# A change to a kernel

A Trainium2 kernel in raw Bass. Each change is traced through the code before it is run; then its result is given, and at the end why.

## The inputs

From the reference program:

~~~python
D_MODEL = 1024
BATCH = 1
SEQ = 512
DEPTH = 4
DEC_BATCH = 8
DEC_SEQ = 1
PAST_LEN = 4096
PAGE_SIZE = 128
N_MIXERS = 3
N_SCONV_LAYERS = (DEPTH + 2) // 3
N_RWKV_LAYERS = (DEPTH + 1) // 3
N_GLA_LAYERS = DEPTH // 3
CONV_W = 3
RMS_EPS = 1e-6
N_MOD = 6
RWKV_HEAD = 64
RWKV_HEADS = D_MODEL // RWKV_HEAD
RWKV_DECAY_LORA = 64
RWKV_A_LORA = 64
RWKV_GATE_LORA = 128
RWKV_GN_EPS = 64e-5
GLA_HEADS = 4
GLA_DK_TOTAL = D_MODEL // 2
GLA_DV_TOTAL = D_MODEL
GLA_DK = GLA_DK_TOTAL // GLA_HEADS
GLA_DV = GLA_DV_TOTAL // GLA_HEADS
GLA_GATE_RANK = 16
GLA_GATE_NORMALIZER = 16.0
GLA_CHUNK = 64
D_FF = ((8 * D_MODEL // 3 + 127) // 128) * 128
kernel_name = 'hybrid_sconv_rwkv7_gla_convffn_adaln_step'
~~~

The reference program's inputs, by name, type and shape:

~~~text
x_prompt: float32 [1, 512, 1024]
x_sample: float32 [8, 1, 1024]
state_conv_a: float32 [2, 8, 2, 1024]
state_shift_b: float32 [1, 8, 1024]
state_wkv_b: float32 [1, 8, 16, 64, 64]
state_gla_c: float32 [1, 8, 4, 128, 256]
state_conv_ffn: float32 [4, 8, 2, 2816]
c_prompt: float32 [1, 1024]
c_sample: float32 [8, 1024]
ada_w: float32 [4, 1024, 6144]
ada_b: float32 [4, 6144]
norm_g: float32 [4, 4, 1024]
sconv_w_in: float32 [2, 1024, 3072]
sconv_conv_w: float32 [2, 3, 1024]
sconv_w_out: float32 [2, 1024, 1024]
rwkv_mu: float32 [1, 6, 1024]
rwkv_w_rkv: float32 [1, 3, 1024, 1024]
rwkv_w0: float32 [1, 1024]
rwkv_w1: float32 [1, 1024, 64]
rwkv_w2: float32 [1, 64, 1024]
rwkv_a0: float32 [1, 1024]
rwkv_a1: float32 [1, 1024, 64]
rwkv_a2: float32 [1, 64, 1024]
rwkv_g1: float32 [1, 1024, 128]
rwkv_g2: float32 [1, 128, 1024]
rwkv_k_k: float32 [1, 1024]
rwkv_k_a: float32 [1, 1024]
rwkv_r_k: float32 [1, 16, 64]
rwkv_lnx_w: float32 [1, 1024]
rwkv_lnx_b: float32 [1, 1024]
rwkv_w_o: float32 [1, 1024, 1024]
gla_w_in: float32 [1, 1024, 3072]
gla_wa1: float32 [1, 1024, 16]
gla_wa2: float32 [1, 16, 512]
gla_ba: float32 [1, 512]
gla_onorm_g: float32 [1, 256]
gla_w_o: float32 [1, 1024, 1024]
ffn_w_up: float32 [4, 1024, 5632]
ffn_conv_w: float32 [4, 3, 2816]
ffn_conv_b: float32 [4, 2816]
ffn_w_down: float32 [4, 2816, 1024]
~~~

## The kernel

This version passes the check below. Parts that the changes do not touch are left out, as marked.

~~~python
import math
from contextlib import ExitStack
import concourse.bass as bass
from concourse import mybir
F32 = mybir.dt.float32
F32R = mybir.dt.float32r
ALU = mybir.AluOpType
ACT = mybir.ActivationFunctionType
AX = mybir.AxisListType
P = 128
D = 1024
TP = 512
NS = 8
# ... lines 14 to 49 left out
def trunk_kernel(nc, A, O, depth):
    ctx = ExitStack()
    with ctx:
# ... lines 53 to 217 left out
        bank = [ctx.enter_context(nc.psum_tensor(f"bank{i}", [P, 512], F32)) for i in range(8)]
# ... lines 219 to 235 left out
        tile_free = [sem(f"tile_free{i}") for i in range(2)]
# ... lines 237 to 288 left out
        gsq_done, gss_mm, gon_std, gon_done = sem("gsq_done"), sem("gss_mm"), sem("gon_std"), sem("gon_done")
# ... lines 290 to 314 left out
        rk_ready, bonus_mm, g_mm, gated, yhi_done, xy_ready = (sem("rk_ready"), sem("bonus_mm"), sem("g_mm"),
                                                               sem("gated"), sem("yhi_done"), sem("xy_ready"))
# ... lines 317 to 349 left out
        count = dict(blk=0, tile=0, unit=0, ada=GT, norm=0, split=0)
# ... lines 351 to 360 left out
        pre = 0
        for l in range(depth):
            mixer = l % 3
            norm("pre", l, mod=mod_m, group=2 * l, pre=pre, post=post, full=mixer == 1, half=2 * l + 1)
            count["split"] += 1
            pre += 1
            if mixer == 0:
                phase("sconv", l, KT // 2, 6, 6, 2, 6, pre=pre)
            elif mixer == 1:
                phase("rproj", l, 1, 28, 28, 0, GT, pre=pre)
                phase("rwkv", l, 0, 0, 0, 0, 0)
            else:
                phase("gproj", l, 1, 26, 26, 0, GT, pre=pre)
                phase("gla", l, 0, 0, 0, 0, 0)
            hid_x = mixer == 0
            phase("out", l, KT // 2, 2, 2, 0, 0, pre=pre,
                  x=((hid_hi, hid_lo, hid_ready, count["unit"] - KT), (u_hi, u_lo, xy_ready, 0),
                     (go_hi, go_lo, xy_ready, KT))[mixer],
                  proj=proj if hid_x else proj_b)
            norm("post", l, mod=mod_m, sub=1, post=post, proj=proj if hid_x else proj_b, half=2 * l + 2)
            post += 1
            norm("pre", l, mod=mod_f, group=2 * l + 1, pre=pre, post=post, full=False, half=2 * l + 2)
            count["split"] += 1
            pre += 1
            phase("up", l, FT // 2, 4, 4, 2, 0, pre=pre, up_unit=l * FT)
            phase("down", l, KT // 2, 6, 2, 0, 6 if l + 1 < depth else 0, proj=proj)
            norm("post", l, mod=mod_f, sub=3, post=post, proj=proj, half=2 * l + 3)
            post += 1
        NBLK, NUNIT = count["blk"], count["unit"]
        for p in plan:
            p["last"] = p["kind"] == "down" and p["l"] == depth - 1
        def tile_in(p, j):
            return p["tile"] // 2 + 3 + j // 2
        def halves(x, z):
# ... lines 395 to 401 stand in the diff
            return 2 <= h < HALVES
        def pair_of(p, slot):
            pair = slot + (KT // 2 if in_norms(p["ada"] // GT) else 0)
            return pair if pair < GT // 2 else None
        def raw_turn(h, pair):
            return pair if h == 1 else GT // 2 + (h - 2) * 9 + (pair - 3 if pair else 0)
        def ahead_of(h):
            return ahead["down" if h % 2 else 2 if h == 6 else 0]
        def prep_banks(k):
            i = 4 + 2 * (k % 2)
            return bank[i], bank[i + 1]
        def ada_group(p):
            return p["ada"] // GT
        block = ctx.enter_context(nc.Block())
        @block.sync
        def _(sp):
            for t in range(4):
                sp.dma_start(x_rows[:, t, :], A["x_prompt"][0, t * P:(t + 1) * P, :]).then_inc(rows_loaded, 16)
            def load_block(n, s, src, c0=0):
                sp.wait_ge(lo_done, n + 1)
                nk = src.shape[1]
                m = src.shape[2]
                sp.dma_start(w_raw[:, s, 0:nk, c0:c0 + m], src).then_inc(w_loaded[s], 16)
            def ada_columns(h, i):
                src = A["ada_w"][h // 2].rearrange("(k p) c -> p k c", p=P)
                c0 = (h % 2) * GT * P + i // KT * ADA_W
                return src[:, i % KT, c0:c0 + ADA_W]
            def load_ada_pair(h, pair):
# ... lines 430 to 449 left out
            for p in plan:
# ... lines 451 to 537 left out
                elif p["kind"] == "up":
                    w = A["ffn_w_up"][l].rearrange("(k p) c -> p k c", p=P)
                    st = A["state_conv_ffn"][l].rearrange("b r c -> (b r) c")
                    with sp.Fori(0, p["iters"]) as it:
# ... lines 542 to 585 left out
        def _(pool):
# ... lines 587 to 635 left out
            def low(n, s):
                pool.wait_ge(hi_done, n + 1)
                pool.tensor_tensor(w_lo[:, s, :, :], w_raw[:, s, :, :], w_hi[:, s, :, :].bitcast(F32),
                                   ALU.subtract).then_inc(lo_done, 1)
            def tails(q, e, ready):
                pool.wait_ge(ready, q + 1)
# ... lines 642 to 644 left out
            low(0, 0)
            for p in plan:
                n0, q0 = p["blk"], p["unit"]
                last = p["last"]
                if p["kind"] == "post" and n0 < NBLK or p["kind"] == "pre" and p["pre"] == 0:
                    low(n0 + 1, 1)
                elif p["kind"] == "sconv":
                    def conv_tile(it, e, ahead):
                        n, k = n0 + 6 * it + 3 * e, 3 * e
                        low(n + 2, k % 2)
                        low(n + 3, (k + 1) % 2)
                        tails(q0 + 2 * it + e, e, gate_ready)
                        if ahead:
                            low(n + 4, k % 2)
                    with pool.Fori(0, p["iters"] - 1) as it:
                        conv_tile(it, 0, True)
                        conv_tile(it, 1, True)
                    conv_tile(p["iters"] - 1, 0, True)
                    conv_tile(p["iters"] - 1, 1, False)
                elif p["kind"] == "rproj":
# ... lines 665 to 678 left out
                    low(n0 + 4, 0)
                    for i in range(2):
                        nb = n0 + 4 + KT * i
                        with pool.Fori(0, KT // 2) as it:
                            for e in range(2):
                                low(nb + 2 * it + e + 1, (e + 1) % 2)
                    def key_product(k):
                        pool.wait_ge(knorm_done, k + 2)
                        pool.wait_ge(kk_ready, k + 2)
                        pool.tensor_tensor(rw_k[:, k, :], rw_k[:, k, :], p_f[k % 2][:, :], ALU.mult).then_inc(keys_ready, 1)
                    for b in range(1, KT):
                        low(n0 + 20 + b, b % 2)
                        if b == KT - 2:
                            key_product(0)
                            key_product(1)
                    for k in range(2, KT):
                        key_product(k)
                elif p["kind"] == "gproj":
                    def level_args(lvl):
                        if lvl == 0:
                            pool.wait_ge(gargs_ready, G_SUM)
                        elif 2 <= lvl < NL - 1:
                            pool.wait_ge(glevel_mm, 2 * lvl)
                        elif lvl == NL - 1:
                            pool.wait_ge(g_turned, NGC)
                        z = G_LEVELS[lvl]
                        e0, e1 = halves(g_ex[2 if lvl == NL - 1 else lvl % 2][:, :, :], z)
                        G0, G1 = halves(g_G[:, :, :], z)
                        ref = G0[:, :, :, z - 1:z].to_broadcast([P, GH, TP // (2 * z), z])
                        pool.tensor_tensor(e1, G1, ref, ALU.subtract)
                        pool.tensor_tensor(e0, ref, G0, ALU.subtract).then_inc(g_pool_done, 1)
                    for b in range(2, 2 + GT):
                        low(n0 + b, b % 2)
                        lvl = {11: 0, 12: 1, 14: 2, 15: 3, 16: 4, 17: 5, 18: 6}.get(b)
                        if lvl is not None:
# ... lines 714 to 719 stand in the diff
                            pool.wait_ge(go_copied, 2 * c + g + 1)
                            ks, ts = slice(4 * g, 4 * g + 4), slice(c * GC, (c + 1) * GC)
                            pool.tensor_tensor(g_og[:, ks, ts], g_og[:, ks, ts], g_o[:, ks, ts], ALU.mult)\
                                .then_inc(g_pool_done, 1)
                    pool.wait_ge(go_copied, 2 * NGC + 1)
                    pool.tensor_tensor(g_og[:, :, TP:T], g_og[:, :, TP:T], g_o[:, :, TP:T], ALU.mult)\
                        .then_inc(g_pool_done, 1)
                    for k in range(KT):
                        pool.wait_ge(yhi_done, KT + k + 1)
                        pool.tensor_tensor(go_lo[:, k, :], prod[:, k % 2, :], go_hi[:, k, :].bitcast(F32),
                                           ALU.subtract).then_inc(xy_ready, 1)
                elif p["kind"] == "rwkv":
                    def masked(w, q, g, lvl):
                        if lvl:
                            pool.wait_ge(t1_mm, 10 * w + 2 * lvl + g - 1)
                        else:
                            pool.wait_ge(mmt_ready, 12 * w + g + 1)
                        m = head_up[:, lvl + 1, :].unsqueeze(1).to_broadcast([P, 2, HD])
                        pool.tensor_tensor(ct[:, 2 * g:2 * g + 2, :], sc[q][:, 2 * g:2 * g + 2, HD:2 * HD], m,
                                           ALU.mult).then_inc(ct_ready, 1)
                    with pool.Fori(0, NCH) as c:
                        for q in range(2):
                            for lvl in range(len(LEVELS)):
                                for g in range(2):
                                    masked(2 * c + q, q, g, lvl)
                    pool.wait_ge(bd_ready, 2 * NCH)
                    for k in range(KT):
                        pool.tensor_tensor(rw_r[:, k, :], rw_r[:, k, :], rw_k[:, k, :], ALU.mult).then_inc(rk_ready, 1)
                    for k in range(KT):
                        if k == 7:
                            low(n0, n0 % 2)
                        pool.wait_ge(yhi_done, k + 1)
# ... lines 752 to 758 stand in the diff
                    def hidden_tile(it, e, ahead):
                        tails(q0 + 2 * it + e, e, gate_ready)
                        low(n0 + 4 * it + 2 * e + 2, 0)
                        if ahead:
                            low(n0 + 4 * it + 2 * e + 3, 1)
                    with pool.Fori(0, p["iters"] - 1) as it:
                        hidden_tile(it, 0, True)
                        hidden_tile(it, 1, True)
                    hidden_tile(p["iters"] - 1, 0, True)
                    hidden_tile(p["iters"] - 1, 1, False)
                elif p["kind"] == "down":
                    iters = p["iters"] - last
                    if iters:
                        with pool.Fori(0, iters) as it:
                            for k in range(6):
                                low(n0 + 6 * it + k + 1, (k + 1) % 2)
                    if last:
                        for k in range(5):
                            low(n0 + 6 * iters + k + 1, (k + 1) % 2)
        @block.scalar
        def _(act):
            act.dma_start(c_rows[0:1, :], A["c_prompt"]).then_inc(rows_loaded, 16)
            act.dma_start(c_rows[1:NSEQ, :], A["c_sample"]).then_inc(rows_loaded, 16)
            act.dma_start(xs_rows[:, :], A["x_sample"].rearrange("b o d -> (b o) d")).then_inc(rows_loaded, 16)
            for g, r, k, ap in pieces:
                act.dma_start(vec_rows[r:r + k, g, :], ap).then_inc(vecs_loaded, 16)
            act.wait_ge(rows_loaded, 16 * NLOADS)
# ... lines 786 to 792 left out
            def high(n, s):
                act.wait_ge(w_loaded[s], 16 * half_of(n) + 16)
                act.wait_ge(block_done, n + 1)
                act.activation(w_hi[:, s, :, :], w_raw[:, s, :, :], ACT.Copy).then_inc(hi_done, 1)
# ... lines 797 to 825 left out
            high(0, 0)
# ... lines 827 to 843 left out
            for p in plan:
                l, n0, q0, t0 = p["l"], p["blk"], p["unit"], p["tile"]
                last = p["last"]
                if p["kind"] == "pre":
                    i = p["pre"]
# ... lines 849 to 857 left out
                    else:
                        half_of = lambda _n: n0 // 2
                        high(n0 + 1, 1)
                    for k in range(KT):
# ... lines 862 to 871 left out
                        if KT * p["split"] + k >= 2:
                            act.wait_ge(u_ready, KT * p["split"] + k - 1)
# ... lines 874 to 877 left out
                elif p["kind"] == "post":
                    act.wait_ge(ss_done, p["post"] + 1)
                    root()
                    if n0 < NBLK:
                        half_of = lambda _n: n0 // 2
                        high(n0 + 1, 1)
                elif p["kind"] == "sconv":
                    j = l // 3
                    def conv_tile(it, e, ahead):
# ... lines 887 to 892 left out
                        evacuate(None, k % 2, n, csb[:, e, :]).then_inc(tile_free[k % 2], 1)
                        for i in range(2, 4 + ahead):
                            half_of = lambda _n, i=i: n0 // 2 + 3 * it + (k + i) // 2
                            high(n + i, (k + i) % 2)
# ... lines 897 to 905 left out
                        conv_tile(it, 1, it < p["iters"] - 1)
                elif p["kind"] == "rproj":
# ... lines 908 to 925 left out
                    def rank_tile(s, dst):
                        act.wait_ge(block_done, n0 + 2 + s + 3)
                        act.activation(dst[:, 0:HALF], tile_ps[s][0][:, 0:HALF], ACT.Copy)
                        act.activation(dst[:, HALF:T], tile_ps[s][1][:, 0:HALF], ACT.Copy).then_inc(tile_free[s], 2)
# ... lines 930 to 968 left out
                    def prepare(b):
                        if b == 0:
                            act.wait_ge(block_done, n0 + 20 + 2)
                            for e in range(2):
                                act.wait_ge(tile_free[e], t0 // 2 + 10 + 1)
# ... lines 974 to 992 left out
                    for i, dst_slab in enumerate((rw_r, rw_k, rw_v)):
# ... lines 994 to 998 left out
                        for b in range(KT):
                            n, e = nb + b, b % 2
                            if not (i == 2 and b == KT - 1 or i == 0 and b == 0):
                                half_of = lambda _n: (n + 1) // 2
                                high(n + 1, (e + 1) % 2)
                            if i == 2:
                                prepare(b)
                            evacuate(None, e, n, dst_slab[:, b, :]).then_inc(tile_free[e], 1)
# ... lines 1007 to 1012 left out
                elif p["kind"] == "gproj":
                    def gate_rank(n, s):
                        act.wait_ge(block_done, n + 3)
                        act.activation(t_ga[:, s, 0:HALF], tile_ps[s][0][0:8, 0:HALF], ACT.Copy)
                        act.activation(t_ga[:, s, HALF:T], tile_ps[s][1][0:8, 0:HALF], ACT.Copy)\
                           .then_inc(tile_free[s], 1)
# ... lines 1019 to 1021 left out
                    high(n0 + 2, 0)
# ... lines 1023 to 1060 left out
                    for b in range(2, 2 + GT):
                        n, j = n0 + b, b - 2
                        if b < GT + 1:
                            half_of = lambda _n: (n + 1) // 2
                            high(n + 1, (b + 1) % 2)
                        if 3 <= b < 7:
                            gate_head(b - 3)
                        elif b == 7:
                            softplus()
                        elif b == 8:
                            decays()
                        elif b == 9:
                            tail_decays()
                        if 12 <= b < 16:
                            keys_out(b - 12)
                        elif 16 <= b < 24:
                            values_out(b - 16)
                        elif b == 24:
                            rows_out_of()
                        if 11 <= b < 18:
                            level_exp(b - 11)
                        if j == 2 * KT:
                            act.wait_ge(glevel_mm, 2 * (NL - 3) + 4)
                        elif j == 2 * KT + 4:
                            act.wait_ge(glevel_mm, 2 * (NL - 2) + 4)
                        evacuate(None, b % 2, n, g_in[:, j, :]).then_inc(tile_free[b % 2], 1)
                        if j % 2:
                            sums_behind(p, j // 2)
                elif p["kind"] == "gla":
                    for e in range(2):
                        act.wait_ge(tile_free[e], t0 // 2 + 1)
                    for half in range(2):
                        act.activation(g_og[:, 4 * half:4 * half + 4, :], g_og[:, 4 * half:4 * half + 4, :], ACT.Silu)\
# ... lines 1094 to 1099 stand in the diff
                            o = bank[g + 2 * (c % 2)][:, :]
                            act.activation(g_o[:, 4 * g:4 * g + 4, c * GC:(c + 1) * GC],
                                           o.rearrange("p (k t) -> p k t", k=4), ACT.Copy).then_inc(go_copied, 1)
                            if c:
                                act.wait_ge(gss_mm, 2 * (c - 1) + g + 1)
                            act.activation(sq[:, g, 0:512], o, ACT.Square).then_inc(gsq_done, 1)
                    act.wait_ge(gS_ready, NGC)
                    act.dma_start(O["gla_c_prompt"][0, 0].rearrange("h k v -> k h v"), g_S[NGC % 2][:, :, :])\
                       .then_inc(gS_out, 16)
                    act.wait_ge(gs_o_mm, 1)
                    act.activation(g_so, bank[7][:, 0:GDV], ACT.Copy).then_inc(gs_o_copied, 1)
                    act.wait_ge(gs_o_mm, 2)
                    turned = bank[7][:, GDV:2 * GDV].rearrange("p (two h c) -> p h two c", two=2, h=GH)[:, :, :, 0:NS]
                    act.activation(g_o[:, :, TP:T].rearrange("p (h two) s -> p h two s", two=2), turned, ACT.Copy)\
                       .then_inc(go_copied, 1)
                    act.activation(g_sqs.rearrange("p (h two s) -> p h two s", h=GH, two=2), turned, ACT.Square)\
                       .then_inc(gsq_done, 1)
                    act.wait_ge(gss_mm, GSS_ALL)
                    act.activation(std[:, 0:GC + NS], bank[6][:, 0:GC + NS], ACT.Sqrt,
                                   bias=eps_col[:, 0:1], scale=1.0 / GDV).then_inc(gon_std, 1)
                    for k in range(KT):
                        act.wait_ge(gon_done, k + 2)
                        act.activation(go_hi[:, k, :], prod[:, k % 2, :], ACT.Copy).then_inc(yhi_done, 1)
                elif p["kind"] == "rwkv":
                    def exponents(c, q):
                        src, b = rw_G[:, 4 * q:4 * q + 4, ds(HD * c, HD)], bd[q]
                        act.activation(b["Ep"][:, :, 1:HD + 1], src, ACT.Exp)
                        act.activation(b["Em"][:, :, :], src, ACT.Exp, scale=-1.0).then_inc(exp_done, 1)
                    for e in range(2):
                        act.wait_ge(tile_free[e], t0 // 2 + 1)
# ... lines 1130 to 1180 left out
                    act.activation(s_vec[:, 0:6, :], bank[6][:, 0:6 * HD].rearrange("p (j n) -> p j n", j=6), ACT.Copy)\
                       .then_inc(srow_copied, 1)
                    with act.Fori(0, NCH - 1) as c:
                        for q in range(2):
                            scan_step(c, q, True, True)
                    for q in range(2):
                        scan_step(NCH - 1, q, q == 0, False)
                    act.dma_start(g2[:, :], A["rwkv_g2"][0]).then_inc(g2_loaded, 16)
                    act.activation(warm[:, :], eps_col[:, :], ACT.Sqrt)
                    act.wait_ge(srow_turned, 2)
                    act.activation(rw_y[:, :, TP:T], bank[6][:, 0:KT * NS].rearrange("p (b k) -> p k b", k=KT),
                                   ACT.Copy).then_inc(srow_copied, 1)
                    act.wait_ge(srow_turned, 3)
                    act.activation(wkv_out[:, :, :], bank[7][:, :].rearrange("p (i t) -> p i t", i=KT), ACT.Copy)\
                       .then_inc(wkv_copied, 1)
                    for k in range(KT):
                        act.wait_ge(centred, max(k + 2, 3))
                        if k >= 2:
                            act.wait_ge(var_mm, k - 1)
                        act.activation(gn_tmp[:, k % 2, :], rw_y[:, k, :], ACT.Square).then_inc(csq_done, 1)
                    act.wait_ge(var_mm, KT)
                    act.activation(std[:, 0:TG], bank[4][:, 0:TG], ACT.Sqrt, bias=eps_gn[:, 0:1], scale=1.0 / HD)\
                       .then_inc(gstd_done, 1)
                    for k in range(KT):
                        act.wait_ge(gated, k + 1)
                        act.activation(u_hi[:, k, 0:TP], gated_sb[:, k % 2, 0:TP], ACT.Copy).then_inc(yhi_done, 1)
                    act.wait_ge(wkv_out_done, 32)
                    half_of = lambda _n: n0 // 2
# ... lines 1209 to 1225 stand in the diff
                    act.activation(warm[:, :], eps_col[:, :], ACT.Silu)
                    def hidden_tile(it, e, ahead):
                        nonlocal half_of
                        n, q, m = n0 + 4 * it + 2 * e, q0 + 2 * it + e, 2 * it + e
                        act.wait_ge(conv_done, q + 1)
                        act.wait_ge(tail_copied, q + 1)
                        place_state(q, e)
                        act.wait_ge(block_done, n + 3)
                        act.activation(gate[:, e, 2:2 + HALF], tile_ps[0][0][:, 0:HALF], ACT.Copy)
                        act.activation(gate[:, e, 2 + HALF:2 + TP], tile_ps[0][1][:, 0:TP - HALF], ACT.Copy)
                        act.activation(gate[:, e, TP + 4:GW:3], tile_ps[0][1][:, TP - HALF:HALF], ACT.Copy)\
                           .then_inc(gate_ready, 1)
                        act.wait_ge(gate_ready, q + 1)
                        act.sem_inc(tile_free[0], 1)
                        half_of = lambda _n: n0 // 2 + 2 * it + e + 1
                        high(n + 2, 0)
                        act.wait_ge(conv_done, q + 3)
                        act.activation(conv[:, e, 0:CWD], conv[:, e, 0:CWD], ACT.Silu,
                                       bias=vec("ffn_conv_b", l * FT + m)).then_inc(silu_done, 1)
                        if ahead:
                            high(n + 3, 1)
                        rows_to_dram(q, q0 // 2 + it, e,
                                     O["conv_ffn_prompt"][l, 0, :, ds(m * P, P)],
                                     O["conv_ffn_sample"][l, :, 1, ds(m * P, P)])
                    with act.Fori(0, p["iters"] - 1) as it:
                        hidden_tile(it, 0, True)
                        hidden_tile(it, 1, True)
                    hidden_tile(p["iters"] - 1, 0, True)
                    hidden_tile(p["iters"] - 1, 1, False)
                elif p["kind"] == "down":
                    act.activation(warm[:, :], eps_col[:, :], ACT.Sqrt)
                    def down(it, final):
                        for e in range(2):
                            for i in range(3):
# ... lines 1260 to 1262 left out
                                if not (final and last and k == 5):
                                    high(n0 + 6 * it + k + 1, (k + 1) % 2)
# ... lines 1265 to 1267 left out
                            if final and e:
                                square_last(e, n0 + 6 * it + 3 * e + 2, 2 * l + 1)
                            evacuate(None, e, n0 + 6 * it + 3 * e + 2, dst).then_inc(tile_free[e], 1)
# ... lines 1271 to 1281 left out
        def _(pe):
# ... lines 1283 to 1335 left out
            def gemm(n, s, slot, xh, xl, k0, nk, start, stop, ready=None, width=P, between=None):
                pe.wait_ge(hi_done, n + 1)
                for k in range(nk):
                    if ready is not None:
                        pe.wait_ge(ready[0], ready[1] + k + 1)
                    for i, x in enumerate((xh, xl)):
# ... lines 1342 to 1348 left out
                for k in range(nk):
                    for half in range(2):
                        mm = pe.matmul(tile_ps[slot][half][0:width, 0:HALF], w_lo[:, s, k, 0:width],
                                       xh[:, k0 + k, half * HALF:(half + 1) * HALF], start=False, stop=stop and k == nk - 1)
                return mm.then_inc(block_done, 1)
            def gemm_pair(n, pre, xh, xl, ready, hi=(uhi_done, None), weights=(w_hi, w_lo), start=True, stop=True):
                pe.wait_ge(hi_done, n + 2)
                pe.wait_ge(lo_done, n + 4)
                pe.wait_ge(us_ready, pre)
                for k in range(KT):
                    pe.wait_ge(hi[0], (ready[1] if hi[1] is None else hi[1]) + k + 1)
                    for s in range(2):
                        for i, w in enumerate(weights):
                            for half in range(2):
                                pe.matmul(tile_ps[s][half][:, 0:HALF], w[:, s, k, :],
                                          xh[:, k, half * HALF:(half + 1) * HALF],
                                          start=(start and k == 0 and i == 0), stop=False)
                    pe.wait_ge(ready[0], ready[1] + k + 1)
                    for s in range(2):
                        for half in range(2):
                            mm = pe.matmul(tile_ps[s][half][:, 0:HALF], weights[0][:, s, k, :],
                                           xl[:, k, half * HALF:(half + 1) * HALF], start=False,
                                           stop=(stop and k == KT - 1))
                        if k == KT - 1:
                            mm.then_inc(block_done, 1)
# ... lines 1374 to 1382 left out
            def token_sums(squares, first, final):
                for g in range(NG):
                    mm = pe.matmul(sums_ps[g * QUAD:(g + 1) * QUAD, 0:TG], ones[:, :], squares[:, g * TG:(g + 1) * TG],
                                   start=first, stop=final)
                return mm
            def group_sums(out, cols, squares, first, final):
                for g in range(NG):
                    mm = pe.matmul(out[g * QUAD:(g + 1) * QUAD, 0:TG], cols, squares[:, g * TG:(g + 1) * TG],
                                   start=first, stop=final)
# ... lines 1392 to 1443 left out
            for p in plan:
                l, n0, q0, a0, t0 = p["l"], p["blk"], p["unit"], p["ada"], p["tile"]
                if p["kind"] == "pre":
                    if p["pre"]:
                        statistics(p["pre"], p["half"])
# ... lines 1449 to 1459 left out
                elif p["kind"] == "sconv":
                    pe.wait_ge(mod_ready, ada_group(p))
                    pe.wait_ge(std_done, p["norm"])
                    def conv_tile(it, e, first=False):
                        q = q0 + 2 * it + e
                        turn_state(q, q0 // 2 + it, e)
                        for i in range(3):
                            k = 3 * e + i
                            if first and i == 0:
                                pe.wait_ge(tile_free[0], t0 // 2 + 1)
                                pe.wait_ge(tile_free[1], t0 // 2 + 1)
                                gemm_pair(n0, p["pre"], u_hi, u_lo, (u_ready, KT * (p["split"] - 1)))
                            elif not (first and i == 1):
                                pe.wait_ge(tile_free[k % 2], t0 // 2 + 3 * it + k // 2 + 1)
# ... lines 1474 to 1481 left out
                elif p["kind"] == "rproj":
# ... lines 1483 to 1488 left out
                    for e in range(2):
                        pe.wait_ge(tile_free[e], t0 // 2 + 1)
                    gemm_pair(n0, p["pre"], xb_hi, xb_lo, (u_ready, KT * (p["split"] - 1)), stop=False)
                    pe.wait_ge(usb_done, KT * p["pre"])
# ... lines 1493 to 1497 left out
                    gemm_pair(n0 + 2, p["pre"], u_hi, u_lo, (x_ready, 0), (xhi_done, 0), (dw_hi, dw_lo), start=False)
# ... lines 1499 to 1540 left out
                    for i in range(3):
                        x = (xb_hi, xb_lo) if i % 2 == 0 else (u_hi, u_lo)
                        nb, tb = n0 + 4 + KT * i, t0 + 4 + KT * i
                        for it in range(KT // 2):
                            for e in range(2):
                                pe.wait_ge(tile_free[e], tb // 2 + it + 1)
                                if i == it == 0:
                                    if e:
                                        gemm_pair(nb, p["pre"], xb_hi, xb_lo, (x_ready, KT), (xhi_done, KT))
# ... lines 1550 to 1556 left out
                elif p["kind"] == "gproj":
                    pe.wait_ge(mod_ready, ada_group(p))
                    for k in range(2):
                        pe.wait_ge(tile_free[k], t0 // 2 + 1)
                        gemm(n0 + k, k, k, u_hi, u_lo, 0, KT, True, True,
                             (u_ready, KT * (p["split"] - 1)) if k == 0 else None, width=8)
                    def tile_here(j):
                        pe.wait_ge(tile_free[j % 2], tile_in(p, j))
                    def gate_mm(k):
                        if k:
                            pe.wait_ge(ggate_done, k)
                        else:
                            pe.wait_ge(wa2_loaded, 16)
                            pe.wait_ge(tile_free[1], t0 // 2 + 2)
# ... lines 1571 to 1627 left out
                    for b in range(2, 2 + GT):
                        j = b - 2
                        pe.wait_ge(tile_free[b % 2], t0 // 2 + 2 + j // 2)
# ... lines 1631 to 1646 left out
                elif p["kind"] == "gla":
# ... lines 1648 to 1678 left out
                    for e in range(2):
                        pe.wait_ge(tile_free[e], t0 // 2 + 1)
# ... lines 1681 to 1686 left out
                    outputs(1)
                    pe.wait_ge(mod_ready, 2 * l + 2)
                    chunk_sums(0)
                    state_mm(2)
                    outputs(2)
                    chunk_sums(1)
                    state_mm(3)
                    outputs(3)
                    chunk_sums(2)
                    pe.wait_ge(gsample_ready, G_QD)
                    pe.wait_ge(gS_loaded, 32)
                    pe.matmul(bank[7][:, 0:GDV], g_diag[:, :], g_rows[:, P:3 * P], start=True, stop=False)
                    for b in range(NS):
                        for hd in range(GH):
                            mm = pe.matmul(bank[7][hd * QUAD:hd * QUAD + NS, 0:GDV], g_qd[:, hd, b * NS:(b + 1) * NS],
                                           g_sS[:, b * GH + hd, :], start=False, stop=(b == NS - 1))
                    mm.then_inc(gs_o_mm, 1)
                    chunk_sums(3)
                    pe.wait_ge(gs_o_copied, 1)
                    for half in range(2):
                        mm = pe.transpose(bank[7][:, GDV + half * P:GDV + (half + 1) * P], g_so[:, half * P:(half + 1) * P],
                                          ident[:, :])
                    mm.then_inc(gs_o_mm, 1)
                    pe.wait_ge(gsq_done, GSQ_ALL)
                    for k in range(KT):
                        c0 = QUAD - 1 - k // 2
                        for g in range(NG):
                            mm = pe.matmul(bank[6][g * QUAD:(g + 1) * QUAD, GC:GC + NS], tile_cols[:, c0:c0 + QUAD],
# ... lines 1715 to 1721 stand in the diff
                            o = left[:, c * GC:c * GC + n] if c < NGC - 1 else right[:, 0:n]
                            r = c * QUAD + hd
                            mm = pe.matmul(o, ident[:, r:r + 1].to_broadcast([P, P]), rstd[:, 0:n], start=True, stop=True)
                        mm.then_inc(gss_mm, 1)
                elif p["kind"] == "rwkv":
                    pe.wait_ge(consts_ready, 4)
                    for e in range(2):
                        pe.wait_ge(tile_free[e], t0 // 2 + 1)
                    pe.wait_ge(kk_ready, KT + 1)
                    heads = [slice(hh * HD, (hh + 1) * HD) for hh in range(2)]
                    def both(out, left, right, start=True, stop=True):
                        for rs in heads:
                            mm = pe.matmul(out(rs), left(rs), right(rs), start=start, stop=stop)
                        return mm
                    def scores_among(w, q, i):
                        b, o = bd[q], bank[4 + (i + 1) % 4]
                        if i == 0:
                            pe.wait_ge(bd_ready, w + 1)
                        both(lambda rs: o[rs, 0:HD], lambda rs: b["ZR"][rs, i, 0:HD], lambda rs: b["B"][rs, i, :])
                        both(lambda rs: o[rs, HD:3 * HD], lambda rs: b["B"][rs, i, :], lambda rs: b["ZR"][rs, i, :])
                    def scores_of_keys(w, q, i):
                        b, o = bd[q], bank[4 + (i + 1) % 4]
                        both(lambda rs: o[rs, 3 * HD:5 * HD], lambda rs: b["K"][rs, i, :],
                             lambda rs: b["ZR"][rs, i, :]).then_inc(sc_done, 1)
                    def turn(src, bk):
                        for i in range(4):
                            mm = both(lambda rs: bank[bk][rs, i * HD:(i + 1) * HD], lambda rs: src(rs, i),
# ... lines 1749 to 1906 left out
                    spread_sample()
                    pe.wait_ge(g2_loaded, 16)
                    pe.wait_ge(ynorm_done, KT + 1)
                    for k in range(KT):
                        c0 = (3 * KT + k) * NS
                        pe.matmul(bank[5][:, c0:c0 + NS], g2[:, k * P:(k + 1) * P], t_g[:, TP:T], start=True, stop=True)
                    pe.wait_ge(wkv_copied, 1)
                    for k in range(KT):
                        if k >= 2:
                            pe.wait_ge(gated, k - 1)
                        pe.matmul(bank[6 + k % 2][:, :], g2[:, k * P:(k + 1) * P], t_g[:, 0:TP], start=True, stop=True)\
                          .then_inc(g_mm, 1)
                        if k + 2 < KT:
                            spread_tile(k + 2)
                elif p["kind"] == "out":
                    xh, xl, ready, r0 = p["x"]
                    def out_block(it, e):
                        pe.wait_ge(tile_free[e], t0 // 2 + it + 1)
                        gemm(n0 + 2 * it + e, e, e, xh, xl, 0, KT, True, True, (ready, r0) if e == 0 else None)
                    def sample_products(r):
                        if r:
                            pe.wait_ge(gs_ready, r)
                        else:
                            pe.wait_ge(gsample_ready, G_KZ)
                        for b in (2 * r, 2 * r + 1):
                            for hd in range(GH):
                                rs = slice(hd * QUAD, hd * QUAD + NS)
                                mm = pe.matmul(bank[4 + hd][:, (b % 2) * GDV:(b % 2 + 1) * GDV], g_kz[rs, b, :],
# ... lines 1935 to 1944 stand in the diff
                                out_block(it, e)
                elif p["kind"] == "up":
                    pe.wait_ge(std_done, p["norm"])
                    def hidden_tile(it, e, first=False):
                        q = q0 + 2 * it + e
                        turn_state(q, q0 // 2 + it, e)
                        if first:
                            pe.wait_ge(tile_free[0], t0 // 2 + 1)
                            pe.wait_ge(tile_free[1], t0 // 2 + 1)
                            gemm_pair(n0, p["pre"], u_hi, u_lo, (u_ready, KT * (p["split"] - 1)))
                        else:
                            for part in range(2):
                                pe.wait_ge(tile_free[part], t0 // 2 + 2 * it + e + 1)
                                gemm(n0 + 4 * it + 2 * e + part, part, part, u_hi, u_lo, 0, KT, True, True)
                        turn_tail(q, e)
                    hidden_tile(0, 0, True)
                    hidden_tile(0, 1)
                    with pe.Fori(1, p["iters"]) as it:
                        for e in range(2):
                            hidden_tile(it, e)
                elif p["kind"] == "down":
                    if l + 1 < depth:
                        pe.wait_ge(mod_ready, ada_group(p))
                    def down_pair(it):
                        for e in range(2):
                            pe.wait_ge(tile_free[e], t0 // 2 + it + 1)
                            for i, (k0, nk) in enumerate(DOWN_K):
                                k = 3 * e + i
# ... lines 1973 to 1991 left out
        def _(dve):
# ... lines 1993 to 2011 left out
            for s in (small_copied, tile_free[0], tile_free[1]):
# ... lines 2013 to 2061 left out
            def times_tile(e, slot, t_after):
                dve.tensor_tensor(prod[:, e, 0:HALF], conv[:, e, 0:HALF], tile_ps[slot][0][:, 0:HALF], ALU.mult)
                dve.tensor_tensor(prod[:, e, HALF:TP], conv[:, e, HALF:TP], tile_ps[slot][1][:, 0:TP - HALF], ALU.mult)
                dve.tensor_tensor(prod[:, e, TP:T], conv[:, e, TP + 2:CWD:3], tile_ps[slot][1][:, TP - HALF:HALF],
                                  ALU.mult).then_inc(tile_free[slot], 1)
                dve.wait_ge(tile_free[slot], t_after)
# ... lines 2068 to 2079 left out
            for p in plan:
                l, n0, q0, a0, t0 = p["l"], p["blk"], p["unit"], p["ada"], p["tile"]
                if p["kind"] == "pre":
                    i, mod = p["pre"], p["mod"]
# ... lines 2084 to 2099 left out
                    xh, xl = (xb_hi, xb_lo) if p["full"] else (u_hi, u_lo)
# ... lines 2101 to 2105 left out
                    link(dve.tensor_copy(xh[:, :, TP:T], s8[:, 0]))
                    dve.tensor_tensor(xl[:, :, TP:T], s8[:, 0], xh[:, :, TP:T].bitcast(F32), ALU.subtract)\
                       .then_inc(us_ready, 1)
                    for k in range(KT):
# ... lines 2110 to 2113 left out
                        dve.tensor_tensor(xl[:, k, 0:TP], x, xh[:, k, 0:TP].bitcast(F32),
# ... lines 2115 to 2132 left out
                elif p["kind"] == "sconv":
                    j = l // 3
                    b, s, PER = base[0], step[0], 2 * 3
                    with dve.Fori(0, p["iters"]) as it:
                        loop_steps(PER, it)
                        for e in range(2):
                            q, m, n, k = q0 + 2 * it + e, 2 * it + e, n0 + 6 * it + 3 * e, 3 * e
                            dve.wait_ge(tile_free[k % 2], t0 // 2 + 3 * it + k // 2 + 2)
# ... lines 2141 to 2149 left out
                            dve.sem_inc(tile_free[sl], 1)
                            conv3(q, e, "sconv_conv_w", j * 3 * KT, m, KT)
                            dve.wait_ge(block_done, n + 5)
                            times_tile(e, k % 2, t0 // 2 + 3 * it + (k + 2) // 2 + 2)
# ... lines 2154 to 2157 left out
                elif p["kind"] == "rproj":
# ... lines 2159 to 2161 left out
                    dve.wait_ge(usb_done, KT * p["pre"])
# ... lines 2163 to 2207 left out
                elif p["kind"] == "gproj":
                    def tile_here(j):
                        dve.wait_ge(tile_free[j % 2], tile_in(p, j))
# ... lines 2211 to 2286 left out
                elif p["kind"] == "gla":
# ... lines 2288 to 2308 left out
                    dve.reciprocal(rstd[:, 0:GC + NS], std[:, 0:GC + NS]).then_inc(gon_done, 1)
                    dve.wait_ge(g_pool_done, GP_CHUNKS)
                    for k in range(KT):
# ... lines 2312 to 2318 left out
                        ins.then_inc(gon_done, 1)
                    dve.wait_ge(yhi_done, 2 * KT)
                    link(dve.memset(gate[:, :, 0:2], 0.0))
                elif p["kind"] == "rwkv":
# ... lines 2323 to 2431 left out
                    with dve.Fori(0, NCH - 1) as c:
# ... lines 2433 to 2502 left out
                elif p["kind"] == "up":
                    b, s, PER = base[0], step[0], 2 * 3
                    with dve.Fori(0, p["iters"]) as it:
                        loop_steps(PER, it)
                        for e in range(2):
# ... lines 2508 to 2512 left out
                            times_tile(e, 1, t0 // 2 + 2 * it + e + 2)
# ... lines 2514 to 2516 left out
                elif p["kind"] in ("out", "down"):
# ... lines 2518 to 2521 left out
                    def square(it, e):
                        dve.wait_ge(tile_free[e], t0 // 2 + it + 2)
# ... lines 2524 to 2539 left out
                    else:
                        with dve.Fori(0, p["iters"] - 1) as it:
# ... lines 2542 to 2581 left out
~~~

## The check

Each version is built for the chip and then run in the instruction-level simulator with its race detector on. The run must end, and the outputs must be finite and agree with the reference within bounds. A version can fail by a data race, a semaphore race, a deadlock, NaN or inf, wrong values, a read of memory that it has not written, or a refusal by the build. The simulator fills memory that was never written with NaN and refuses most reads of bytes that still belong to an earlier tile.

## Change 1, to the kernel above

~~~diff
--- before.py
+++ after.py
@@ -395,7 +395,7 @@
             v = x.rearrange("p h (b t) -> p h b t", t=2 * z)
             return v[:, :, :, 0:z], v[:, :, :, z:2 * z]
         def head_banks(hd):
-            i = 2 + 2 * (hd % 3)
+            i = 4 if hd == 3 else 2 + 2 * hd
             return bank[i], bank[i + 1]
         HALVES = 2 * depth
         def in_norms(h):
@@ -714,6 +714,7 @@
                             level_args(lvl)
                 elif p["kind"] == "gla":
                     low(n0, 0)
+                    low(n0 + 1, 1)
                     pool.wait_ge(gsilu_done, 2)
                     for c in range(NGC):
                         for g in range(2):
@@ -752,7 +753,9 @@
                         pool.tensor_tensor(u_lo[:, k, 0:TP], gated_sb[:, k % 2, 0:TP], u_hi[:, k, 0:TP].bitcast(F32),
                                            ALU.subtract).then_inc(xy_ready, 1)
                 elif p["kind"] == "out":
-                    with pool.Fori(0, p["iters"]) as it:
+                    if p["l"] % 3 == 2:
+                        low(n0 + 2, 0)
+                    with pool.Fori(p["l"] % 3 // 2, p["iters"]) as it:
                         for e in range(2):
                             low(n0 + 2 * it + e + 1, (e + 1) % 2)
                 elif p["kind"] == "up":
@@ -1094,6 +1097,7 @@
                            .then_inc(gsilu_done, 1)
                     half_of = lambda _n: n0 // 2
                     high(n0, 0)
+                    high(n0 + 1, 1)
                     for c in range(NGC):
                         for g in range(2):
                             act.wait_ge(go_mm, 2 * c + g + 1)
@@ -1209,17 +1213,20 @@
                     high(n0, n0 % 2)
                 elif p["kind"] == "out":
                     act.activation(warm[:, :], eps_col[:, :], ACT.Sqrt)
-                    def out_pair(it, final):
+                    def out_pair(it, final, split=False):
                         for e in range(2):
                             n = n0 + 2 * it + e
                             nonlocal half_of
                             half_of = lambda _n, e=e: n0 // 2 + it + (e + 1) // 2
-                            high(n + 1, (e + 1) % 2)
+                            if not split or e:
+                                high(n + 1, (e + 1) % 2)
                             if final and e:
                                 square_last(e, n, 2 * l)
                             dst = p["proj"][:, ds(2 * it + e, 1), :].rearrange("p a t -> p (a t)")
                             evacuate(None, e, n, dst).then_inc(tile_free[e], 1)
-                    with act.Fori(0, p["iters"] - 1) as it:
+                    if l % 3 == 2:
+                        out_pair(0, False, True)
+                    with act.Fori(l % 3 // 2, p["iters"] - 1) as it:
                         out_pair(it, False)
                     out_pair(p["iters"] - 1, True)
                 elif p["kind"] == "up":
@@ -1715,7 +1722,7 @@
                                            g_sqs[:, k * NS:(k + 1) * NS], start=(k == 0), stop=(k == KT - 1))
                     mm.then_inc(gss_mm, 1)
                     for hd in range(GH):
-                        pe.wait_ge(gon_done, 3 if hd == 3 else 1)
+                        pe.wait_ge(gon_done, 5 if hd == 3 else 1)
                         for c in range(NGC):
                             n = GC if c < NGC - 1 else GC + NS
                             left, right = head_banks(hd)
@@ -1935,10 +1942,14 @@
                                                g_rows[rs, P:3 * P], start=True, stop=True)
                         mm.then_inc(gkv_mm, 1)
                     if l % 3 == 2:
-                        for b in range(2 * p["iters"]):
+                        for e in range(2):
+                            pe.wait_ge(tile_free[e], t0 // 2 + 1)
+                        gemm_pair(n0, p["pre"], xh, xl, (ready, r0), (yhi_done, r0))
+                        sample_products(0)
+                        for b in range(2, 2 * p["iters"]):
                             out_block(b // 2, b % 2)
-                            if b < NS // 2:
-                                sample_products(b)
+                            if b <= NS // 2:
+                                sample_products(b - 1)
                     else:
                         with pe.Fori(0, p["iters"]) as it:
                             for e in range(2):
~~~

### Trace

1. Hunks in order.
 - `head_banks`: head 3 moves from banks 2,3 to banks 4,5; heads 0, 1, 2 keep (2,3), (4,5), (6,7).
 - Pool, `gla`: adds `low(n0 + 1, 1)`, touching `w_lo` slot 1, `hi_done` and `lo_done`.
 - Pool, `out`: for l%3==2 a lone `low(n0 + 2, 0)`, and the loop starts at 1.
 - ACT, `gla`: adds `high(n0 + 1, 1)`, touching `w_loaded[1]`, `block_done` and `hi_done`.
 - ACT, `out`: trip 0 is peeled with `split=True`, which skips `high(n0 + 1, 1)`.
 - PE, `gla`: the wait before head 3 becomes `gon_done` 5 instead of 3.
 - PE, `out`: blocks 0 and 1 become one `gemm_pair`; `sample_products` moves.

2. Head 3 bank reuse. Is head 1 fully read before head 3 overwrites banks 4,5? `dve.reciprocal(rstd...)` gives `gon_done` 1, and each k ends with `ins.then_inc(gon_done, 1)`, so k done means value k+2; ACT's `act.wait_ge(gon_done, k + 2)` uses the same count. A head covers two k (GDV = 256 = two groups of 128). Head 0 is finished at 3, head 1 (k=2,3) at 5. The wait of 5 names exactly the new predecessor, so the overwrite is ordered. The DVE body (lines 2312 to 2318) is left out; the shared `head_banks` function carries the move to any reader that calls it.

3. Can PE's wait for 5 block for ever? It needs DVE to finish k=0..3, hence heads 0 and 1, whose matmuls precede it in the PE stream with their `gss_mm` increments. The `prod[:, k % 2]` buffers are released by ACT (`go_hi`) and Pool (`go_lo`), neither of which waits on head 3. There is no cycle.

4. Weight counters in `gla`. `phase("gla", l, 0, ...)` has no blocks, so its n0 is that of `out`, and the slot numbers show n0 even. `high(n)` waits `block_done` n+1, and `gemm_pair` waits `lo_done` n+4 for a low of n+1; both fit counters that begin at 2. For n0+1: ACT waits `w_loaded[1]` for 16*(n0//2)+16, where slot 1 has had n0//2 earlier loads, and `block_done` n0+2, meaning block n0-1, the last of `gproj`, is finished. That PE work precedes `gla`. Pool's `low(n0 + 1, 1)` waits `hi_done` n0+2, which the new ACT line supplies.
 Old `w_hi`/`w_lo` slot 1 data is last read by block n0-1, which that same `block_done` covers.

5. Is raw block n0+1 loaded early enough? `load_block` waits `lo_done` n0+2, satisfied by the low of n0-1 in `gproj`. Where sync places that load is in left-out lines, so nothing printed decides a blockage there; the printed conditions themselves are met. ACT reaches the wait before its `go_mm` work, so this queue position remains the least visible point.

6. Pool in `out`. The old sequence was low n0+1, n0+2, ..., n0+8. The new one has n0+1 in `gla`, then n0+2, then from it=1: n0+3 slot 1, n0+4 slot 0, up to it=3: n0+7, n0+8. Each occurs once, in order. For l%3 of 0 or 1, `l % 3 // 2` is 0 and nothing changes.

7. ACT in `out`. Peeled trip, e=0: no high, evacuate n0. e=1: `half_of` is n0//2+1, `high(n0 + 2, 0)` waits `block_done` n0+3, which block n0 gives; then evacuate n0+1. Fori 1..2 does highs n0+3 to n0+6, and the final trip n0+7, n0+8. Nothing is lost or doubled, and tile evacuations stay eight.

8. `gemm_pair(n0, p["pre"], xh, xl, (ready, r0), (yhi_done, r0))`. The out phase is given `pre=pre`, already incremented, so `us_ready` is long met. r0 is `KT` = 8. The high wait is `yhi_done` 9 at k=0 and 16 at k=7: the rwkv phase made 8 increments and `go_hi` k makes 8+k+1, as Pool's own `yhi_done, KT + k + 1` shows. The low wait, `xy_ready` 8+k+1, matches Pool's `go_lo`. `hi_done` n0+2 and `lo_done` n0+4 are met by step 4. `block_done` increments once per slot at k=7, total two, as two `gemm` calls gave.
 The start flag is set at k=0, i=0 for each slot and half. One matmul output stays within a bank: HALF is 260 fp32 against 512.

9. Does the pair write PSUM still being read? It writes `tile_ps` of both slots. The definition is left out; the reuse of banks 0..3 by `gla` outputs behind `tile_free` waits points to banks 0..3. At k=0 only DVE's k=0 is known done through `yhi_done`, while head 0 in banks 2,3 also serves k=1. Is k=1 still reading? PE already passed `gon_done` 5 before head 3, so k=0..3 are read and banks 2,3 are free. Heads 2 and 3 then live in 4..7. With head 3 left in 2,3 the pair would have collided, and the Trainium skill's PSUM page says two engines on one bank and quadrant raise an error; the bank move removes that overlap.
 Bank 0,1 contents read by ACT (`Copy`, `Square`) are covered by PE's `gsq_done, GSQ_ALL`. Both `tile_free` waits are `t0 // 2 + 1`, the state at the end of `gproj`.

10. `sample_products`. Old: r=0..3 after blocks 0..3. New: r=0 after the pair; b=2,3,4 give r=1,2,3, and b=5..7 none. All four run once. r=0 writes banks 4..7: the pair waited `xy_ready` 16, so every `prod` k was written and DVE has read heads 2 and 3. That closes the new neighbour. r≥1 waits `gs_ready` r from DVE.
 Might DVE wait for a square whose block PE issues later? `square(it, e)` waits `t0 // 2 + it + 2`. If update r follows square r, update 0 needs r=0 after the pair, and square(0,1) needs block 1, already in the pair; r=1 then follows block 2, which needs ACT's evacuation of block 0 and highs and lows, none of them printed as waiting on DVE updates. Update 2 needs r=2 after block 3, likewise reachable. DVE lines 2524 to 2539 are left out; no printed wait closes a cycle.

11. Operand legality: new `low` and `high` calls use existing SBUF tensors, Pool touches no PSUM, and PE writes the same PSUM shapes as other pairs.

12. Weighing. The riskiest new access is the pair's early write into slot 1 while DVE still normalises heads; PE's `gon_done` 5 together with head 3 in banks 4,5 closes it. Remaining doubt lies in the unprinted sync load order and DVE state updates, where a hang would be the likeliest failure. The printed counts all agree, so the forecast is that the version passes.

Verdict before the run: it passes the check (chance of passing: 83 in 100).

### Result

The version passed the check. It also gave the right result on a Trainium2 chip.

## Why change 1 passed

A near version failed with a data race:

~~~text
PsumBankConflict: PSUM bank conflict (core 0): DVE READ(bank2) and the earlier PE WRITE(bank2) both use PSUM bank 2, partitions 0-31, and nothing orders them: the earlier instruction is PE instruction #16296 and engine DVE is only synchronized with PE instructions through #16249.
Prior Instruction I-19971 :  PE Matmult out=[dt.float32@bank2_set:[[512, 128], [1, 260]]] in=[dt.float32r@go_lo_146_set+1560:[[4160, 128], [1, 260]], dt.float32r@w_hi_56_set+1408:[[2048, 128], [1, 128]]] start_tensor_calc=False stop_tensor_calc=False tile_size=(128, 128) tile_position=(0, 0) 
[cut]
~~~

From that version to this one:

~~~diff
--- before.py
+++ after.py
@@ -396,5 +396,5 @@
             return v[:, :, :, 0:z], v[:, :, :, z:2 * z]
         def head_banks(hd):
-            i = 2 + 2 * (hd % 3)
+            i = 4 if hd == 3 else 2 + 2 * hd
             return bank[i], bank[i + 1]
         HALVES = 2 * depth
@@ -1723,5 +1723,5 @@
                     mm.then_inc(gss_mm, 1)
                     for hd in range(GH):
-                        pe.wait_ge(gon_done, 3 if hd == 3 else 1)
+                        pe.wait_ge(gon_done, 5 if hd == 3 else 1)
                         for c in range(NGC):
                             n = GC if c < NGC - 1 else GC + NS
~~~

The weak point is output blocks 0 and 1 becoming one `gemm_pair`: it writes slot 1 at `k = 0`, while DVE may still be normalising later heads from PSUM. The code decides it. The pair's per-`k` waits, `yhi_done` and `xy_ready`, prove only that the `k` tiles so far were produced, so any bank the pair writes must already be read.

`i = 4 if hd == 3 else 2 + 2 * hd` puts head 3 in banks 4 and 5, leaving only head 0 in 2 and 3. `pe.wait_ge(gon_done, 5 if hd == 3 else 1)` then does two jobs. The reciprocal gives 1 and each `k` adds 1, so 5 means `k = 0..3` are done: head 1 is read before head 3 reuses 4 and 5, and head 0 is read before PE reaches the pair.

The near version kept head 3 in banks 2 and 3 and waited for 3. Its message names a PE write to bank 2 from `go_lo` at +1560, which is 3 × 520, with `w_hi` at +1408, which is 1024 + 384: slot 1, `k = 3`. The unordered DVE read of bank 2 is likely head 3's product; the message does not name the head. The Trainium skill's PSUM page says such a same-bank, same-quadrant overlap raises a hardware error; the near version on a chip is not run.

The trace in hindsight. Step 9 decided it, with step 2's count: banks 2 and 3 hold only head 0, and `gon_done` 5 proves `k = 0..3` read before the pair starts. Its remark that head 3 left in 2,3 "the pair would have collided" is what the near version's message shows for bank 2. Step 9 inferred the tile banks, whose definition is left out; the message confirms bank 2 for slot 1, first half. Steps 5 and 10 rested on left-out lines, the sync load order and the DVE state updates; the simulator pass and the correct chip run show that neither hangs the kernel.

To carry over. When separate matmul blocks are merged so that both PSUM slots are written from the first k step, list which other engine may still read those banks, and check that a wait before the first write, not the per-k input waits, covers that reader.
